# A change to a kernel

A Trainium2 kernel in raw Bass. Each change is traced through the code before it is run; then its result is given, and at the end why.

## The inputs

From the reference program:

~~~python
D_MODEL = 1024
BATCH = 1
SEQ = 256
DEPTH = 2
DEC_BATCH = 8
DEC_SEQ = 4
PAST_LEN = 1024
PAGE_SIZE = 128
N_EVEN = (DEPTH + 1) // 2
N_ODD = DEPTH // 2
EPS = 1e-6
D_A = D_MODEL // 2
CONV_A_WIDTH = 31
GDN_HEADS = 4
GDN_DK = 128
GDN_DV = 128
GDN_CONV = 4
GDN_CHUNK = 64
QKV_W = GDN_HEADS * (2 * GDN_DK + GDN_DV)
IN_AB = 2 * D_A + QKV_W + GDN_HEADS * GDN_DV + 2 * GDN_HEADS
C_PATTERNS = ((128, 1), (512, 4), (2048, 16))
N_GROUPS = len(C_PATTERNS)
C_HEADS = 8
C_HD = D_MODEL // C_HEADS
ROT_DIM = C_HD // 4
ROPE_THETA = 500000.0
ATT_BLOCK = 128
IN_C = 3 * N_GROUPS * C_HEADS * C_HD
PEER_HEADS = 8
N_KEYS = 128
N_EXPERTS = N_KEYS * N_KEYS
PEER_TOPK = 16
PEER_DKEY = 128
PEER_HALF = PEER_DKEY // 2
PEER_BLOCK = 128
PLE_DIM = 256
kernel_name = 'hybrid_conv_delta_dilated_peer_decode_step'
~~~

The reference program's inputs, by name, type and shape:

~~~text
x_prompt: float32 [1, 256, 1024]
x_sample: float32 [8, 4, 1024]
state_conv_a: float32 [1, 8, 30, 512]
state_conv_qkv: float32 [1, 8, 3, 1536]
state_delta: float32 [1, 8, 4, 128, 128]
cache_kv_w128: float32 [1, 8, 128, 2, 8, 128]
cache_kv_w512: float32 [1, 8, 512, 2, 8, 128]
cache_kv_w2048: float32 [1, 8, 1024, 2, 8, 128]
p_prompt: float32 [2, 1, 256, 256]
p_sample: float32 [2, 8, 4, 256]
norm_mix: float32 [2, 1024]
norm_ffn: float32 [2, 1024]
norm_ple: float32 [2, 1024]
norm_final: float32 [1024]
w_in_ab: float32 [1, 1024, 3080]
conv_a_w: float32 [1, 31, 512]
conv_a_b: float32 [1, 512]
ln_a_g: float32 [1, 512]
ln_a_b: float32 [1, 512]
conv_qkv_w: float32 [1, 4, 1536]
a_log: float32 [1, 4]
dt_bias: float32 [1, 4]
gdn_norm_g: float32 [1, 128]
w_out_ab: float32 [1, 1024, 1024]
w_in_c: float32 [1, 1024, 9216]
w_out_c: float32 [1, 1024, 1024]
peer_wq: float32 [2, 1024, 1024]
peer_keys: float32 [2, 8, 2, 128, 64]
peer_u: float32 [2, 16384, 1024]
peer_v: float32 [2, 16384, 1024]
ple_gate: float32 [2, 1024, 1024]
ple_proj: float32 [2, 256, 1024]
~~~

## The kernel

This version passes the check below. Parts that the changes do not touch are left out, as marked.

~~~python
from contextlib import ExitStack
import numpy as np
import concourse.bass as bass
from concourse import mybir
F32 = mybir.dt.float32
U32 = mybir.dt.uint32
ALU = mybir.AluOpType
ACT = mybir.ActivationFunctionType
AX_X = mybir.AxisListType.X
D = 1024
KC = D // 128
SEQ, DEC_B, DEC_T = 256, 8, 4
PAST = 1024
NS = DEC_B * DEC_T
NTOK = SEQ + NS
# ... lines 16 to 25 left out
PATTERNS = ((128, 1), (512, 4), (2048, 16))
NG, CH, HD = 3, 8, 128
# ... lines 28 to 30 left out
PH, NKEY, TOPK = 8, 128, 16
SLOTS = PH * TOPK
PLE = 256
ATT_SCALE = HD ** -0.5
class Chain:
    def __init__(self, eng, sem):
        self.eng, self.sem, self.n = eng, sem, 0
    def step(self, ins):
        self.n += 1
        ins.then_inc(self.sem, 1)
    def settle(self, lag=0):
        if self.n - lag > 0:
            self.eng.wait_ge(self.sem, self.n - lag)
    def __call__(self, ins):
        self.step(ins)
        self.settle()
class Phase:
# ... lines 48 to 55 left out
    def sb(self, name, shape, dt=F32):
        return self.ctx.enter_context(self.nc.sbuf_tensor(f"{self.name}_{name}", shape, dt))
    def ps(self, name, shape):
        return self.ctx.enter_context(self.nc.psum_tensor(f"{self.name}_{name}", shape, F32))
    def sem(self, name):
        self.sems.append(self.nc.alloc_semaphore(f"{self.name}_{name}"))
        return self.sems[-1]
def broadcast_rows(dram_row, n, parts=128):
    return bass.AP(tensor=dram_row.tensor, offset=dram_row.offset, ap=[[0, parts], [1, n]])
def over(ap, axis, n):
    pat = [list(p) for p in ap.ap]
    pat.insert(axis, [0, n])
    return bass.AP(tensor=ap.tensor, offset=ap.offset, ap=pat)
def shape_constants():
# ... lines 70 to 72 left out
    tok = np.concatenate([np.arange(SEQ), PAST + np.tile(np.arange(DEC_T), DEC_B), np.zeros(96)])
    inv = 1.0 / (np.float32(THETA) ** (np.arange(0, ROT, 2, dtype=np.float32) / np.float32(ROT)))
    ang = (tok.astype(np.float32)[:, None] * inv.astype(np.float32)[None, :]).astype(np.float32)
    cos, sin = np.cos(ang.astype(np.float64)), np.sin(ang.astype(np.float64))
    cc = np.concatenate([cos, cos, -sin, sin], 1)
    c["rope"] = cc.reshape(3, 128, 64).transpose(1, 0, 2).reshape(128, 192)
    c["four"] = np.tile(np.eye(32), (4, 1))
    c["iota"] = np.tile(np.arange(16.0), (128, 1))
    g = []
    for size in (CHUNK, DEC_T):
        same = i[:, None] // size == i[None, :] // size
        g += [same & (i[:, None] <= i[None, :]), same, same & (i[:, None] > i[None, :])]
    for lev in range(6):
        s = 1 << lev
        g.append((i[:, None] // (2 * s) == i[None, :] // (2 * s))
                 & (i[:, None] % (2 * s) >= s) & (i[None, :] % (2 * s) < s))
    c["gdn"] = np.stack([m.astype(float) for m in g], 1).reshape(128, -1)
    c["owner"] = np.repeat((i[:32, None] // DEC_T == np.arange(DEC_B)[None]).astype(float), 1, 1)
    c["owner"] = np.tile(c["owner"], (4, 1))
    m = np.full((128, 2, NG, SEQ), NEG)
    for it in range(2):
        rel = (it * 128 + i)[:, None] - np.arange(SEQ)[None]
        for gi, (win, dil) in enumerate(PATTERNS):
            m[:, it, gi][(rel >= 0) & (rel % dil == 0) & (rel // dil <= win // dil)] = 0
    c["band"] = m.reshape(128, -1)
    s = np.full((128, 2, 7 * 128 + 3 * NS), NEG)
    for p in range(128):
        b4, t = p // 32, p % DEC_T
# ... lines 101 to 112 stand in the diff
    with ExitStack() as ctx:
        P = Phase(nc, ctx, name)
        gain_b, sq, st = P.sb("gain", [128, D]), P.sb("sq", [128, 3, D]), P.sb("st", [128, 3, 3])
        pt = [P.ps(f"pt{t}", [128, KC * 128]) for t in range(3)] if hT is not None else None
        gain_in, mean_ready, root_ready, rows_ready, cols_ready, stored, steps = (
            P.sem(s) for s in ("gain_in", "mean_ready", "root_ready", "rows_ready", "cols_ready", "stored",
                               "dve_steps"))
        hT_done = P.sem("hT_done")
        with nc.Block() as block:
            @block.sync
            def _(sp):
                sp.dma_start(gain_b[:], broadcast_rows(gain, D)).then_inc(gain_in, 16)
                if out is not None:
                    for t, (o, p) in enumerate(TILES):
                        sp.wait_ge(rows_ready, t + 1)
                        sp.dma_start(out[t], h[0:p, t, :]).then_inc(stored, 16)
                    sp.wait_ge(stored, 48)
            @block.scalar
            def _(act):
                act.wait_ge(mean_ready, 1)
                nc.scalar.activation(st[:, :, 1], st[:, :, 0], ACT.Sqrt).then_inc(root_ready, 1)
                if hT is not None:
                    for t, (o, p) in enumerate(TILES):
                        act.wait_ge(cols_ready, t + 1)
                        nc.scalar.activation(
                            hT[:, :, o:o + p], pt[t][:, 0:KC * 128].rearrange("q (k c) -> q k c", k=KC)[:, :, 0:p],
                            ACT.Copy).then_inc(hT_done, 1)
            @block.vector
            def _(dve):
# ... lines 142 to 148 left out
                nc.vector.tensor_scalar(st[:, :, 0], st[:, :, 0], 1.0 / D, EPS, ALU.mult, ALU.add).then_inc(
# ... lines 150 to 157 left out
            if hT is not None:
                @block.tensor
                def _(pe):
                    for t, (o, p) in enumerate(TILES):
                        pe.wait_ge(rows_ready, t + 1)
                        for k in range(KC):
                            last = nc.tensor.transpose(pt[t][:, k * 128:k * 128 + p],
                                                       h[0:p, t, k * 128:(k + 1) * 128], K["ident"][0:p, 0:p])
                        last.then_inc(cols_ready, 1)
BANKS = 6
def linear_phase(nc, name, K, xT, w, kc, width, rows, consume, on="vector", ring=3, extra_sb=None,
# ... lines 169 to 171 left out
    with ExitStack() as ctx:
        P = Phase(nc, ctx, name)
# ... lines 174 to 176 left out
        w_in = [P.sem(f"w_in{r}") for r in range(ring)]
        product_ready, bank_free, steps = P.sem("product_ready"), P.sem("bank_free"), P.sem("steps")
# ... lines 179 to 183 left out
        with nc.Block() as block:
            @block.sync
            def _(sp):
                for c, (c0, n) in enumerate(chunks):
                    if c >= ring:
                        sp.wait_ge(product_ready, done_by[c - ring])
                    sp.dma_start(wt[:, c % ring, :, 0:n], wv[:, :, c0:c0 + n]).then_inc(w_in[c % ring], 16)
# ... lines 191 to 217 left out
def add_rows_phase(nc, name, K, xT, w):
    x = K["x"]
    def consume(eng, c, part, acc, ch, ex):
        o, p = TILES[part]
        cols = x[0:p, part, c * 512:(c + 1) * 512]
# ... lines 223 to 227 left out
    linear_phase(nc, name, K, xT, w, KC, width, False, consume, on="scalar")
def conv_phase(nc, name, K, T, zT, mixT, conv, cache_out):
    with ExitStack() as ctx:
        P = Phase(nc, ctx, name)
# ... lines 232 to 243 left out
        p_hist, p_w = P.ps("p_hist", [128, 1024]), P.ps("p_w", [128, 512])
# ... lines 245 to 247 left out
        dve_steps, tail_ready, tail_copied, stored = (
            P.sem(s) for s in ("dve_steps", "tail_ready", "tail_copied", "stored"))
# ... lines 250 to 252 left out
        mark = {}
        with nc.Block() as block:
            @block.vector
            def _(dve):
# ... lines 257 to 284 left out
                def conv_taps(taps, tiles, pad, smp, wt, acc, bias):
                    for k in range(taps):
                        for c in range(tiles):
                            for part in range(2):
                                if k:
                                    ch.settle(lag=2 * tiles - 1)
                                if part == 0:
                                    src, dst = pad[:, c, k:k + SEQ], acc[:, c, 0:SEQ]
                                else:
                                    src = smp[:, c, :, k:k + DEC_T]
                                    dst = acc[:, c, SEQ:].rearrange("p (b t) -> p b t", b=DEC_B)
# ... lines 296 to 337 left out
            def _(sp):
                st = T["state_conv_a"][0].rearrange("b r c -> (b r) c")
# ... lines 340 to 359 left out
            def _(pe):
# ... lines 361 to 383 left out
                for n in range(4):
                    pe.wait_ge(dve_steps, mark["sum", n])
                    pe.wait_ge(tail_copied, 4)
                    src = ca if n == 0 else tmp
                    for c in range(4):
                        dst = p_sum[:, 0:NTOK] if n < 2 else p_sum[:, c * 512:c * 512 + NTOK]
# ... lines 390 to 393 left out
            def _(act):
                nc.scalar.activation(zT[:, 4:8, :], zT[:, 4:8, :], ACT.Sigmoid).then_inc(sig_ready, 1)
                for r in range(4):
                    act.wait_ge(tail_ready, r + 1)
                    src = p_sum[0:62 if r == 0 else 35, r * 512:(r + 1) * 512]
                    dst = tail_a[:] if r == 0 else tail_q[:, (r - 1) * 512:r * 512]
# ... lines 400 to 405 left out
                for c in range(4):
                    nc.scalar.activation(mixT[:, c, :], ca[:, c, :], ACT.Silu, scale=wa[:, c, 32:33],
                                         bias=wa[:, c, 33:34]).then_inc(silu_ready, 1)
# ... lines 409 to 412 left out
def delta_phase(nc, name, K, T, hT, zT, conv, mixT, cache_out):
# ... lines 414 to 435 left out
    with ExitStack() as ctx:
        P = Phase(nc, ctx, name)
# ... lines 438 to 453 left out
        S, vn, vs = P.sb("S", [128, 4, 128]), P.sb("v_new", [128, 4, 128]), P.sb("v_new_s", [NS, 4, 128])
# ... lines 455 to 458 left out
        bank = [P.ps(f"bank{i}", [128, 512]) for i in range(8)]
        loaded, dve_steps, act_steps, stored = (P.sem(s) for s in ("loaded", "dve_steps", "act_steps", "stored"))
        turn = {"gates": P.sem("gate_turn"), "main": P.sem("main_turn")}
        turn.update({t: P.sem(f"tile{t}_turn") for t in range(3)})
        heads = [b[:].rearrange("q (h c) -> q h c", h=4) for b in bank]
        ident = K["ident"]
# ... lines 465 to 480 left out
        with nc.Block() as block:
# ... lines 482 to 621 left out
            def _(dve):
                ch = Chain(dve, dve_steps)
                V = nc.vector
                TT, TS, STT = V.tensor_tensor, V.tensor_scalar, V.scalar_tensor_tensor
# ... lines 626 to 748 left out
        P = Phase(nc, ctx, name)
        rows = P.sb("rows", [128, 2 * PH, 64])
# ... lines 751 to 754 left out
            def _(sp):
                sp.dma_start(rows[:], keys.rearrange("h c m k -> m (h c) k")).then_inc(loaded, 16)
            @block.tensor
            def _(pe):
                pe.wait_ge(loaded, 16)
                for h in range(PH):
                    last = nc.tensor.transpose(pt[:, h * 128:(h + 1) * 128], rows[:, 2 * h:2 * h + 2, :],
                                               K["ident"][:])
                last.then_inc(ready, 1)
            @block.scalar
            def _(act):
                act.wait_ge(ready, 1)
                nc.scalar.activation(keysT[:], pt[:].rearrange("p (h m) -> p h m", h=PH), ACT.Copy).then_inc(copied, 1)
# ... lines 768 to 778 left out
    before = {l: sum(halves[:i]) for i, l in enumerate(loops)}
# ... lines 780 to 785 left out
        P = Phase(nc, ctx, name)
        NH2 = 2 * PH
        iota = P.sb("iota", [128, 16])
        sc = P.sb("scores", [128, NH2, NKEY])
# ... lines 790 to 800 left out
        dots, weights = P.sb("dots", [128, 3, SLOTS]), P.sb("weights", [128, 3, SLOTS])
# ... lines 802 to 804 left out
        ps = [P.ps("scores_p", [128, NH2 * NKEY]), P.ps("scores_s", [128, 1024])]
# ... lines 806 to 808 left out
        consts_in, dve_steps, score_ready, exp_ready, gelu_ready, idx_copied, issued = (
            P.sem(n) for n in ("consts_in", "dve_steps", "score_ready", "exp_ready", "gelu_ready", "idx_copied",
                               "issued"))
# ... lines 812 to 817 left out
        mark = {}
# ... lines 819 to 943 left out
                def exps(g):
                    act.wait_ge(dve_steps, mark["exp", g])
                    A(be[:, g, 0:heads[g]], be[:, g, 0:heads[g]], ACT.Exp).then_inc(exp_ready, 1)
# ... lines 947 to 970 left out
                def scores(g):
                    o, p = TILES[g]
                    for n in range(2 * PH):
                        r = slice(n % 2 * 64, n % 2 * 64 + 64)
                        q, m = (slice(0, 128), n) if g < 2 else (slice(n // 4 * 32, n // 4 * 32 + 32), n % 4)
                        last = nc.tensor.matmul(score(g, m)[q, :], qT[r, n // 2, o:o + p], keysT[r, n // 2, :],
                                                start=True, stop=True)
                    last.then_inc(score_ready, 1)
# ... lines 979 to 1012 left out
            def _(sp):
                sp.dma_start(iota[:], T["c_iota"]).then_inc(consts_in, 16)
                sp.dma_start(four[:], T["c_four"]).then_inc(consts_in, 16)
                for q in range(4):
                    sp.dma_start(h_s[32 * q:32 * q + 32, :], h[0:NS, 2, :]).then_inc(consts_in, 16)
# ... lines 1018 to 1034 left out
def ple_phase(nc, name, K, T, layer):
    x, hT = K["x"], K["hT"]
    with ExitStack() as ctx:
        P = Phase(nc, ctx, name)
        pr, pT = P.sb("p_rows", [128, 3, PLE]), P.sb("pT", [128, 2, NTOK])
# ... lines 1040 to 1044 left out
        pt_ready, pT_ready, acc_ready, gate_ready, acc_free, dve_steps = (
# ... lines 1046 to 1049 left out
            def _(sp):
                sp.dma_start(pr[:, 0:2, :], T["p_prompt"][layer, 0].rearrange("(t p) d -> p t d", p=128)).then_inc(p_in, 16)
                sp.dma_start(pr[0:NS, 2, :], T["p_sample"][layer].rearrange("b t d -> (b t) d")).then_inc(p_in, 16)
                sp.dma_start(wp[:], T["ple_proj"][layer].rearrange("(k p) n -> p k n", p=128)).then_inc(wp_in, 16)
                for c in range(2):
                    sp.dma_start(wg[:, c, :, :], T["ple_gate"][layer].rearrange("(k p) n -> p k n", p=128)
                                 [:, :, c * 512:(c + 1) * 512]).then_inc(wg_in[c], 16)
# ... lines 1057 to 1094 left out
            def _(dve):
                ch = Chain(dve, dve_steps)
                for n, (c, t) in enumerate(jobs):
                    p = TILES[t][1]
                    dve.wait_ge(gate_ready, n + 1)
                    ch(nc.vector.tensor_tensor(sg[0:p, n % 2, :], sg[0:p, n % 2, :], acc[n % 2][0:p, 1, :], ALU.mult))
                    xs = x[0:p, t, c * 512:(c + 1) * 512]
                    nc.vector.tensor_tensor(xs, xs, sg[0:p, n % 2, :], ALU.add).then_inc(acc_free, 1)
def tail(nc, K, T, layer, phases=99, stop=99):
    h, hT = K["h"], K["hT"]
    norm_phase(nc, f"nf{layer}", K, T["norm_ffn"][layer:layer + 1, :], h, hT)
    with ExitStack() as ctx:
        P = Phase(nc, ctx, f"peer{layer}")
# ... lines 1108 to 1114 left out
def qkv_phase(nc, name, K, T, qP, kP, vP, qS, kS, vS, cache_out):
    hT = K["hT"]
# ... lines 1117 to 1123 left out
    with ExitStack() as ctx:
        P = Phase(nc, ctx, name)
        wt = P.sb("w", [128, WR, KC, 512])
        rope = P.sb("rope", [128, 3, 2, ROT])
        rows = P.sb("rows", [128, 4, 4, HD])
# ... lines 1129 to 1132 left out
        rope_in, product_ready, copied, dve_steps, roped, turned_ready, turned_out, stored = (
# ... lines 1134 to 1136 left out
        with nc.Block() as block:
            @block.sync
            def _(sp):
                sp.dma_start(rope[:], T["c_rope"].rearrange("p (t a r) -> p t a r", t=3, a=2)).then_inc(rope_in, 16)
                for c in range(chunks):
                    if c >= WR:
                        sp.wait_ge(product_ready, 3 * (c - WR + 1))
                    sp.dma_start(wt[:, c % WR, :, :], w[:, :, c * 512:(c + 1) * 512]).then_inc(w_in[c % WR], 16)
            @block.gpsimd
            def _(pool):
                n_out = 0
                for n, (c, t) in enumerate(jobs):
                    kind, gi, half = c // 6, c % 6 // 2, c % 2
# ... lines 1150 to 1152 left out
                    if kind == 1:
                        pool.wait_ge(roped, turned.index(n) + 1)
                        src = rows[0:p, turned.index(n) % 4, :, :]
                    else:
                        pool.wait_ge(copied, n + 1)
                        src = (vP[:, t] if t < 2 else vS[:])[:, gi, half * 4:half * 4 + 4, :]
# ... lines 1159 to 1175 left out
            def _(pe):
                def turn(m):
                    n = turned[m]
                    o, p = TILES[jobs[n][1]]
                    pe.wait_ge(roped, m + 1)
                    if m >= 4:
                        pe.wait_ge(turned_out, m - 3)
                    for h in range(4):
                        last = nc.tensor.transpose(pt[m % 4][:, h * 128:h * 128 + p], rows[0:p, m % 4, h, :],
                                                   K["ident"][0:p, 0:p])
                    last.then_inc(turned_ready, 1)
# ... lines 1187 to 1201 left out
            def _(act):
                for n, (c, t) in enumerate(jobs):
# ... lines 1204 to 1207 left out
                    gi, half = c % 6 // 2, c % 2
                    if c < 12:
# ... lines 1210 to 1213 left out
                        dst = rows[0:p, n % 4, :, :]
                    else:
                        dst = (vP[:, t] if t < 2 else vS[:])[:, gi, half * 4:half * 4 + 4, :]
# ... lines 1217 to 1230 left out
            def _(dve):
# ... lines 1232 to 1235 left out
                for m, n in enumerate(turned):
# ... lines 1237 to 1244 left out
                    V.tensor_tensor(rows[0:p, m % 4, :, 0:ROT], a, b, ALU.add).then_inc(roped, 1)
def prompt_attention_phase(nc, name, K, T, qT, kT, v, mixT):
    units = [(h, it) for it in range(2) for h in range(CH)]
    with ExitStack() as ctx:
        P = Phase(nc, ctx, name)
        band = P.sb("band", [128, 2, NG, SEQ])
        s, pT = P.sb("s", [128, 2, NG, SEQ]), P.sb("pT", [128, 2, NG * 2, 128])
        st = P.sb("stats", [128, 2, 4])
        ps = [P.ps(f"scores{b}", [128, 1024]) for b in range(2)]
        pp = P.ps("turned", [128, 1024])
        po = [P.ps(f"out{b}", [128, 512]) for b in range(2)]
        band_in, score_ready, dve_steps, max_ready, exp_ready, norm_ready, turned, copied, out_ready, out_done = (
            P.sem(x) for x in ("band_in", "score_ready", "dve_steps", "max_ready", "exp_ready", "norm_ready",
                               "turned", "copied", "out_ready", "out_done"))
        with nc.Block() as block:
            @block.sync
            def _(sp):
                sp.dma_start(band[:], T["c_band"].rearrange("p (t g n) -> p t g n", t=2, g=NG)).then_inc(band_in, 16)
            @block.tensor
            def _(pe):
                def scores(n):
                    h, it = units[n]
                    if n >= 2:
                        pe.wait_ge(max_ready, n - 1)
                    for gi in range(NG):
                        last = nc.tensor.matmul(ps[n % 2][:, gi * SEQ:gi * SEQ + 128 * (it + 1)],
                                                qT[:, gi * CH + h, it * 128:(it + 1) * 128],
                                                kT[:, gi * CH + h, 0:128 * (it + 1)], start=True, stop=True)
                    last.then_inc(score_ready, 1)
                scores(0)
                for n, (h, it) in enumerate(units):
                    if n + 1 < len(units):
                        scores(n + 1)
                    pe.wait_ge(norm_ready, n + 1)
# ... lines 1279 to 1286 left out
                    if n >= 2:
                        pe.wait_ge(out_done, n - 1)
# ... lines 1289 to 1292 left out
                    last.then_inc(out_ready, 1)
            @block.vector
            def _(dve):
# ... lines 1296 to 1298 left out
                for n, (h, it) in enumerate(units):
                    w = 128 * (it + 1)
                    sv = s[:, n % 2, :, 0:w]
                    dve.wait_ge(score_ready, n + 1)
                    if n >= 2:
                        dve.wait_ge(turned, n - 1)
                    ch(V.scalar_tensor_tensor(out=sv, in0=ps[n % 2][:, 0:NG * SEQ].rearrange("p (g n) -> p g n", g=NG)[:, :, 0:w],
                                              scalar=ATT_SCALE, in1=band[:, it, :, 0:w], op0=ALU.mult, op1=ALU.add))
                    ch(V.tensor_reduce(st[:, n % 2, 0:1], sv, mybir.AxisListType.XY, ALU.max))
                    V.tensor_scalar(st[:, n % 2, 1:2], st[:, n % 2, 0:1], -1.0, None, ALU.mult).then_inc(max_ready, 1)
                    dve.wait_ge(exp_ready, n + 1)
                    ch(V.reciprocal(st[:, n % 2, 3:4], st[:, n % 2, 2:3]))
                    V.tensor_scalar(sv, sv, st[:, n % 2, 3:4], None, ALU.mult).then_inc(norm_ready, 1)
            @block.scalar
            def _(act):
                for n, (h, it) in enumerate(units):
                    sv = s[:, n % 2, :, 0:128 * (it + 1)]
                    act.wait_ge(max_ready, n + 1)
                    nc.scalar.activation(sv, sv, ACT.Exp, bias=st[:, n % 2, 1:2], accum_out=st[:, n % 2, 2:3]
                                         ).then_inc(exp_ready, 1)
                    act.wait_ge(turned, n + 1)
                    src = pp[:, 0:NG * 256].rearrange("p (g j n) -> p g j n", g=NG, j=2)[:, :, 0:it + 1, :]
                    if n >= 2:
                        act.wait_ge(out_ready, n - 1)
                    nc.scalar.activation(pT[:, n % 2].rearrange("p (g j) n -> p g j n", j=2)[:, :, 0:it + 1, :], src,
                                         ACT.Copy).then_inc(copied, 1)
                    act.wait_ge(out_ready, n + 1)
# ... lines 1326 to 1508 stand in the diff
        ("conv_a_s", (1, DEC_B, 30, D_A)), ("conv_qkv_s", (1, DEC_B, 3, QKV_W)),
        ("delta_s", (1, DEC_B, GH, GD, GD)), ("kv0_s", (1, DEC_B, 128, 2, CH, HD)),
        ("kv1_s", (1, DEC_B, 512, 2, CH, HD)), ("kv2_s", (1, DEC_B, PAST + DEC_T, 2, CH, HD))]
def build(nc, T, phases=99):
    with ExitStack() as ctx:
        P = Phase(nc, ctx, "all", clears=False)
        K = {"x": P.sb("x", [128, 3, D]), "ident": P.sb("ident", [128, 128]), "h": P.sb("h", [128, 3, D]),
             "hT": P.sb("hT", [128, KC, NTOK])}
        x, h, hT = K["x"], K["h"], K["hT"]
        mixT = P.sb("mixT", [128, KC, NTOK])
        x_in = P.sem("x_in")
        with nc.Block() as block:
            @block.sync
            def _(sp):
                sp.dma_start(K["ident"][:], T["c_ident"]).then_inc(x_in, 16)
                sp.dma_start(x[:, 0:2, :], T["x_prompt"][0].rearrange("(t p) d -> p t d", p=128)).then_inc(x_in, 16)
                sp.dma_start(x[0:NS, 2, :], T["x_sample"].rearrange("b t d -> (b t) d")).then_inc(x_in, 16)
                sp.wait_ge(x_in, 48)
        cache_out = P.sem("cache_out")
        norm_phase(nc, "n0", K, T["norm_mix"][0:1, :], h, hT)
        if phases == 1: return dump(nc, T, h)
        with ExitStack() as c2:
            P0 = Phase(nc, c2, "l0")
            zT, conv = P0.sb("zT", [128, 24, NTOK]), P0.sb("conv", [128, 12, NTOK])
            columns_phase(nc, "ab", K, hT, T["w_in_ab"][0], IN_AB - 8, zT)
            conv_phase(nc, "cv", K, T, zT, mixT, conv, cache_out)
            delta_phase(nc, "gd", K, T, hT, zT, conv, mixT, cache_out)
# ... lines 1536 to 1540 left out
        with ExitStack() as c2:
            P1 = Phase(nc, c2, "l1")
            qS, kS = P1.sb("qS", [128, NG * CH, NS]), P1.sb("kS", [128, NG * CH, NS])
            vS = P1.sb("vS", [NS, NG, CH, HD])
# ... lines 1545 to 1557 left out
        with nc.Block() as block:
            @block.sync
            def _(sp):
                sp.wait_ge(cache_out, 16 * NG * DEC_B)
def roll_cache(eng, T, gi, cache_out, samples=range(DEC_B)):
    src, dst = T[f"cache_kv_w{PATTERNS[gi][0]}"][0], T[f"out_kv{gi}_s"][0]
    keep = dst.shape[1] - DEC_T
    drop = src.shape[1] - keep
    for b in samples:
        eng.dma_start(dst[b, 0:keep].rearrange("r k h e -> r (k h e)"),
                      src[b, drop:].rearrange("r k h e -> r (k h e)")).then_inc(cache_out, 16)
def dump(nc, T, x):
    with nc.semaphore("dbg") as s, nc.Block() as block:
        @block.sync
        def _(sp):
            sp.dma_start(T["dbg"][:, 0:2, :], x[:, 0:2, :]).then_inc(s, 16)
            sp.dma_start(T["dbg"][0:NS, 2, :], x[0:NS, 2, :]).then_inc(s, 16)
            sp.wait_ge(s, 32)
# ... lines 1576 to 1581 left out
    T = {k: nc.dram_tensor(f"in_{k}", a.shape, mybir.dt.from_np(a.dtype), kind="ExternalInput").ap()
         for k, a in arrays.items()}
# ... lines 1584 to 1588 left out
~~~

## The check

Each version is built for the chip and then run in the instruction-level simulator with its race detector on. The run must end, and the outputs must be finite and agree with the reference within bounds. A version can fail by a data race, a semaphore race, a deadlock, NaN or inf, wrong values, a read of memory that it has not written, or a refusal by the build. The simulator fills memory that was never written with NaN and refuses most reads of bytes that still belong to an earlier tile.

## Change 1, to the kernel above

~~~diff
--- before.py
+++ after.py
@@ -101,12 +101,13 @@
         for bb in range(2):
             b = bb * 4 + b4
             s[p, bb, t:128] = 0
-            s[p, bb, 128 * (1 + t):128 * (2 + t)] = 0
-            s[p, bb, 640 + 64 * t:640 + 64 * t + 64] = 0
+            for k in range(1, 7):
+                s[p, bb, 128 * k + 32 * t:128 * k + 32 * t + 32] = 0
             s[p, bb, 896 + b * DEC_T:896 + b * DEC_T + t + 1] = 0
             for gi in (1, 2):
                 s[p, bb, 896 + gi * NS + b * DEC_T + t] = 0
     c["samp"] = s.reshape(128, -1)
+    c["spread"] = (i[:NS, None] == np.arange(DEC_B * 128)[None] // 32).astype(float)
     return {k: np.ascontiguousarray(v, dtype=np.float32) for k, v in c.items()}
 def norm_phase(nc, name, K, gain, h, hT=None, out=None):
     x = K["x"]
@@ -1326,183 +1327,286 @@
                     nc.scalar.activation(mixT[:, h, it * 128:(it + 1) * 128], po[n % 2][:, 0:128], ACT.Copy
                                          ).then_inc(out_done, 1)
 def sample_attention_phase(nc, name, K, T, qS, kS, vS, mixT):
-    KT, NB, NEWK = 7, 4, 3
-    WID = KT * 128 + NEWK * NS
+    KT, NB, NT = 7, 4, 8
+    WID = KT * 128 + NG * NS
+    LOADS = 1 + 2 * DEC_T
     caches = [T["cache_kv_w128"][0], T["cache_kv_w512"][0], T["cache_kv_w2048"][0]]
+    h, hT = K["h"], K["hT"]
+    q_rows, out_rows = h[0:NS, 0:2, :], h[:, 2, :]
+    flat = hT[:].rearrange("p k n -> p (k n)")
+    v_new, spread = flat[0:NG * NS, 0:D], flat[0:NS, D:2 * D]
     def key_tiles(dst, b, kv):
         c0, c1, c2 = (c[b, :, kv, :, :].rearrange("r h e -> r (h e)") for c in caches)
-        c1 = c1.rearrange("(r t) c -> r t c", t=4)
-        c2 = c2.rearrange("(r t) c -> r t c", t=16)
-        out = [(dst[:, 0, :], c0), (dst[:, 1:5, :], c1)]
-        for half in range(2):
-            out.append((dst[half * 64:half * 64 + 64, 5:7, :],
-                        c2[:, half:half + 3:2, :]))
+        c1 = c1.rearrange("(m j t) c -> t m j c", j=4, t=PATTERNS[1][1])
+        c2 = c2.rearrange("(m j t) c -> t m j c", j=2, t=PATTERNS[2][1])
+        out = [(dst[:, 0, :], c0)]
+        for t in range(DEC_T):
+            rows = slice(32 * t, 32 * t + 32)
+            out += [(dst[rows, 1:5, :], c1[t]), (dst[rows, 5:7, :], c2[t])]
         return out
     with ExitStack() as ctx:
         P = Phase(nc, ctx, name)
         kc, vc = P.sb("k_rows", [128, 2, KT, D]), P.sb("v_rows", [128, 2, KT, D])
-        kTc = P.sb("k_cols", [128, 2, D])
+        kTc = P.sb("k_cols", [128, 2, 512])
         mask = P.sb("mask", [128, 2, WID])
-        sT, s = P.sb("sT", [128, KT + NEWK, 128]), P.sb("s", [128, D])
-        pT, st = P.sb("pT", [128, KT + NEWK, 128]), P.sb("stats", [128, 4])
-        p_kt = [P.ps(f"keys{b}", [128, 1024]) for b in range(2)]
-        p_sc = P.ps("scores", [128, 512])
+        sT, s = P.sb("sT", [128, 2, NT, 128]), P.sb("s", [128, WID])
+        dots = P.sb("dots", [128, 2, 6, CH])
+        pT, st = P.sb("pT", [128, NT, 128]), P.sb("stats", [128, 4])
+        p_q = [P.ps(f"q_spread{g}", [128, 1024]) for g in range(2)]
         p_w = P.ps("wide", [128, 1024])
-        mask_in, keys_ready, keys_copied, col_ready, col_copied = (
-            P.sem(x) for x in ("mask_in", "keys_ready", "keys_copied", "col_ready", "col_copied"))
+        p_row = [p_w, p_q[0]]
+        p_kt, p_sc = P.ps("keys", [128, 512]), P.ps("scores", [128, 512])
+        const_in, qrow_ready, q_ready, keys_ready, keys_copied, col_ready, col_copied, dots_copied = (
+            P.sem(x) for x in ("const_in", "qrow_ready", "q_ready", "keys_ready", "keys_copied", "col_ready",
+                               "col_copied", "dots_copied"))
         k_in, v_in = ([P.sem(f"{x}{i}") for i in range(2)] for x in ("k_in", "v_in"))
-        new_ready, new_copied, row_ready, dve_steps, max_ready, exp_ready, norm_ready = (
-            P.sem(x) for x in ("new_ready", "new_copied", "row_ready", "dve_steps", "max_ready", "exp_ready",
-                               "norm_ready"))
-        back_ready, back_copied, out_ready, out_done, wide_copied, cols_ready = (
-            P.sem(x) for x in ("back_ready", "back_copied", "out_ready", "out_done", "wide_copied", "cols_ready"))
-        span = lambda k: slice(k * 128, k * 128 + 128) if k < KT else slice(896 + (k - KT) * NS, 896 + (k - KT + 1) * NS)
+        vnew_in, new_ready, new_copied, row_ready, dve_steps, exp_ready = (
+            P.sem(x) for x in ("vnew_in", "new_ready", "new_copied", "row_ready", "dve_steps", "exp_ready"))
+        back_ready, back_copied, out_ready, out_done, cols_ready = (
+            P.sem(x) for x in ("back_ready", "back_copied", "out_ready", "out_done", "cols_ready"))
+        cols = lambda b: slice(b % NB * 32, b % NB * 32 + 32)
+        mark = {}
         with nc.Block() as block:
+            @block.vector
+            def _(dve):
+                ch = Chain(dve, dve_steps)
+                V = nc.vector
+                def dot_products(b):
+                    dve.wait_ge(k_in[b % 2], 16 * LOADS * (b // 2 + 1))
+                    for g, (lo, hi) in enumerate(((1, 5), (5, 7))):
+                        rows = kc[:, b % 2, lo:hi, :]
+                        dve.wait_ge(q_ready, 2 * b + g + 1)
+                        ch.step(V.tensor_tensor(rows, rows, over(p_q[g][:], 1, hi - lo), ALU.mult))
+                        mark["q_used", b, g] = ch.n
+                    if b >= 2:
+                        dve.wait_ge(dots_copied, b - 1)
+                    for g, (lo, hi) in enumerate(((1, 5), (5, 7))):
+                        ch.settle(lag=1)
+                        ch.step(V.tensor_reduce(dots[:, b % 2, lo - 1:hi - 1, :],
+                                                kc[:, b % 2, lo:hi, :].rearrange("p j (h e) -> p j h e", h=CH),
+                                                AX_X, ALU.add))
+                    mark["dots", b] = ch.n
+                def maximum(bb):
+                    dve.wait_ge(row_ready, bb + 1)
+                    ch(V.scalar_tensor_tensor(out=s[:], in0=p_row[bb][:, 0:WID], scalar=ATT_SCALE,
+                                              in1=mask[:, bb, :], op0=ALU.mult, op1=ALU.add))
+                    ch(V.tensor_reduce(st[:, 0:1], s[:], AX_X, ALU.max))
+                    ch.step(V.tensor_scalar(st[:, 1:2], st[:, 0:1], -1.0, None, ALU.mult))
+                    mark["max", bb] = ch.n
+                def normalize(bb):
+                    dve.wait_ge(exp_ready, bb + 1)
+                    ch(V.reciprocal(st[:, 3:4], st[:, 2:3]))
+                    ch.step(V.tensor_scalar(s[:], s[:], st[:, 3:4], None, ALU.mult))
+                    mark["norm", bb] = ch.n
+                def take_out(bb):
+                    dve.wait_ge(out_ready, NB * (bb + 1))
+                    if bb:
+                        dve.wait_ge(cols_ready, bb)
+                    ch.step(V.tensor_copy(out_rows, p_w[:]))
+                    mark["out", bb] = ch.n
+                dve.wait_ge(const_in, 32)
+                for g in range(2):
+                    dve.wait_ge(qrow_ready, g + 1)
+                    ch.step(V.tensor_copy(q_rows[:, g, :], p_q[g][0:NS, :]))
+                mark["q_rows"] = ch.n
+                for b in range(5):
+                    dot_products(b)
+                maximum(0)
+                dot_products(5)
+                normalize(0)
+                dot_products(6)
+                dot_products(7)
+                maximum(1)
+                normalize(1)
+                take_out(0)
+                take_out(1)
+            @block.tensor
+            def _(pe):
+                mm = nc.tensor.matmul
+                def sample(b):
+                    def turn(half):
+                        if b or half:
+                            pe.wait_ge(keys_copied, 2 * b + half)
+                        for h in range(4):
+                            e = slice((half * 4 + h) * 128, (half * 4 + h + 1) * 128)
+                            last = nc.tensor.transpose(p_kt[:, h * 128:(h + 1) * 128], kc[:, b % 2, 0, e],
+                                                       K["ident"][:])
+                        last.then_inc(keys_ready, 1)
+                    def spread_q(g):
+                        pe.wait_ge(dve_steps, mark["q_used", b - 1, g] if b else mark["q_rows"])
+                        for c in range(2):
+                            e = slice(c * 512, c * 512 + 512)
+                            last = mm(p_q[g][:, e], spread[:, b * 128:(b + 1) * 128], q_rows[:, g, e],
+                                      start=True, stop=True)
+                        last.then_inc(q_ready, 1)
+                    def scores(half):
+                        pe.wait_ge(keys_copied, 2 * b + half + 1)
+                        if half == 0 and b >= 2:
+                            pe.wait_ge(col_copied, b - 1)
+                        for h in range(4):
+                            hh = half * 4 + h
+                            last = mm(p_sc[:, b % 2 * 32 + hh * 4:b % 2 * 32 + hh * 4 + 4],
+                                      kTc[:, half, h * 128:(h + 1) * 128], qS[:, hh, 4 * b:4 * b + 4],
+                                      start=True, stop=True)
+                        last.then_inc(col_ready, 1)
+                    pe.wait_ge(k_in[b % 2], 16 * LOADS * (b // 2 + 1))
+                    turn(0)
+                    spread_q(0)
+                    turn(1)
+                    scores(0)
+                    spread_q(1)
+                    scores(1)
+                def new_rows(bb):
+                    if bb:
+                        pe.wait_ge(new_copied, bb)
+                    for gi in range(NG):
+                        for h in range(CH):
+                            q = qS[:, gi * CH + h, 16 * bb:16 * bb + 16].rearrange("e (b t) -> e b t", t=DEC_T)
+                            dst = p_sc[gi * NS:(gi + 1) * NS, 128:256].rearrange("j (b h t) -> j b h t", b=NB, h=CH)
+                            last = mm(dst[:, :, h, :], kS[:, gi * CH + h, :], q, start=True, stop=True)
+                    last.then_inc(new_ready, 1)
+                def to_rows(bb):
+                    pe.wait_ge(new_copied, bb + 1)
+                    pe.wait_ge(col_copied, NB * (bb + 1))
+                    pe.wait_ge(dots_copied, NB * (bb + 1))
+                    for k in range(NT):
+                        r = 128 if k < KT else NG * NS
+                        last = nc.tensor.transpose(p_row[bb][:, k * 128:k * 128 + r], sT[0:r, bb, k, :],
+                                                   K["ident"][0:r, 0:r])
+                    last.then_inc(row_ready, 1)
+                def weights_back(bb):
+                    pe.wait_ge(dve_steps, mark["norm", bb])
+                    for k in range(NT):
+                        r = 128 if k < KT else NG * NS
+                        last = nc.tensor.transpose(p_row[bb][0:r, k * 128:k * 128 + 128],
+                                                   s[:, k * 128:k * 128 + r], K["ident"][:])
+                    last.then_inc(back_ready, 1)
+                def values(b):
+                    pe.wait_ge(back_copied, b // NB + 1)
+                    pe.wait_ge(v_in[b % 2], 16 * LOADS * (b // 2 + 1))
+                    if b == NB:
+                        pe.wait_ge(dve_steps, mark["out", 0])
+                    for c in range(2):
+                        e = slice(c * 512, c * 512 + 512)
+                        for k in range(NT):
+                            l, r = ((pT[:, k, cols(b)], vc[:, b % 2, k, e]) if k < KT else
+                                    (pT[0:NG * NS, k, cols(b)], v_new[:, e]))
+                            last = mm(p_w[cols(b), e], l, r, start=(k == 0), stop=(k == NT - 1))
+                    last.then_inc(out_ready, 1)
+                def to_columns(bb):
+                    pe.wait_ge(dve_steps, mark["out", bb])
+                    if bb:
+                        pe.wait_ge(out_done, bb)
+                    for h in range(CH):
+                        last = nc.tensor.transpose(p_q[1][:, h * 128:(h + 1) * 128],
+                                                   out_rows[:, h * 128:(h + 1) * 128], K["ident"][:])
+                    last.then_inc(cols_ready, 1)
+                for g in range(2):
+                    for h in range(CH):
+                        last = nc.tensor.transpose(p_q[g][0:NS, h * 128:(h + 1) * 128], qS[:, (g + 1) * CH + h, :],
+                                                   K["ident"][:])
+                    last.then_inc(qrow_ready, 1)
+                pe.wait_ge(const_in, 32)
+                for b in range(4):
+                    sample(b)
+                new_rows(0)
+                sample(4)
+                to_rows(0)
+                sample(5)
+                sample(6)
+                weights_back(0)
+                pe.wait_ge(vnew_in, 16 * NG)
+                values(0)
+                sample(7)
+                values(1)
+                new_rows(1)
+                values(2)
+                to_rows(1)
+                values(3)
+                weights_back(1)
+                values(4)
+                to_columns(0)
+                for b in (5, 6, 7):
+                    values(b)
+                to_columns(1)
+            @block.scalar
+            def _(act):
+                A = nc.scalar.activation
+                def keys(b):
+                    for half in range(2):
+                        act.wait_ge(keys_ready, 2 * b + half + 1)
+                        if b:
+                            act.wait_ge(col_ready, 2 * b + half - 1)
+                        A(kTc[:, half, :], p_kt[:], ACT.Copy).then_inc(keys_copied, 1)
+                    act.wait_ge(col_ready, 2 * b + 2)
+                    A(sT[:, b // NB, 0, cols(b)], p_sc[:, b % 2 * 32:b % 2 * 32 + 32], ACT.Copy
+                      ).then_inc(col_copied, 1)
+                def take_dots(b):
+                    act.wait_ge(dve_steps, mark["dots", b])
+                    A(sT[:, b // NB, 1:KT, cols(b)].rearrange("p k (h t) -> p k h t", h=CH),
+                      over(dots[:, b % 2, :, :], 3, DEC_T), ACT.Copy).then_inc(dots_copied, 1)
+                def new_rows(bb):
+                    act.wait_ge(new_ready, bb + 1)
+                    A(sT[0:NG * NS, bb, KT, :], p_sc[0:NG * NS, 128:256], ACT.Copy).then_inc(new_copied, 1)
+                def exps(bb):
+                    act.wait_ge(dve_steps, mark["max", bb])
+                    A(s[:], s[:], ACT.Exp, bias=st[:, 1:2], accum_out=st[:, 2:3]).then_inc(exp_ready, 1)
+                def weights(bb):
+                    act.wait_ge(back_ready, bb + 1)
+                    if bb:
+                        act.wait_ge(out_ready, NB)
+                    A(pT[:, 0:KT, :], p_row[bb][:, 0:KT * 128].rearrange("p (k n) -> p k n", k=KT), ACT.Copy)
+                    A(pT[0:NG * NS, KT, :], p_row[bb][0:NG * NS, KT * 128:NT * 128], ACT.Copy
+                      ).then_inc(back_copied, 1)
+                def to_mix(bb):
+                    act.wait_ge(cols_ready, bb + 1)
+                    dst = mixT[:, :, SEQ + 16 * bb:SEQ + 16 * bb + 16].rearrange("e h (b t) -> e h b t", t=DEC_T)
+                    src = p_q[1][:].rearrange("e (g b h t) -> e g h b t", g=CH, b=NB, h=CH)
+                    for h in range(CH):
+                        last = A(dst[:, h], src[:, h, h], ACT.Copy)
+                    last.then_inc(out_done, 1)
+                keys(0)
+                for b in (1, 2, 3):
+                    keys(b)
+                    take_dots(b - 1)
+                new_rows(0)
+                keys(4)
+                take_dots(3)
+                keys(5)
+                take_dots(4)
+                exps(0)
+                keys(6)
+                take_dots(5)
+                weights(0)
+                keys(7)
+                take_dots(6)
+                new_rows(1)
+                take_dots(7)
+                exps(1)
+                weights(1)
+                to_mix(0)
+                to_mix(1)
             @block.sync
             def _(sp):
-                sp.dma_start(mask[:], T["c_samp"].rearrange("p (b n) -> p b n", b=2)).then_inc(mask_in, 16)
+                sp.dma_start(spread, T["c_spread"]).then_inc(const_in, 16)
+                sp.dma_start(mask[:], T["c_samp"].rearrange("p (b n) -> p b n", b=2)).then_inc(const_in, 16)
                 for b in range(DEC_B):
                     if b >= 2:
-                        sp.wait_ge(keys_ready, KT * (b - 1))
+                        sp.wait_ge(keys_ready, 2 * (b - 1))
+                        sp.wait_ge(dve_steps, mark["dots", b - 2])
                     for to, frm in key_tiles(kc[:, b % 2], b, 0):
                         sp.dma_start(to, frm).then_inc(k_in[b % 2], 16)
             @block.gpsimd
             def _(pool):
+                pool.wait_ge(k_in[0], 16 * LOADS)
+                for gi in range(NG):
+                    pool.dma_start(v_new[gi * NS:(gi + 1) * NS, :], vS[:, gi].rearrange("j h e -> j (h e)")
+                                   ).then_inc(vnew_in, 16)
                 for b in range(DEC_B):
                     if b >= 2:
                         pool.wait_ge(out_ready, b - 1)
                     for to, frm in key_tiles(vc[:, b % 2], b, 1):
                         pool.dma_start(to, frm).then_inc(v_in[b % 2], 16)
-            @block.tensor
-            def _(pe):
-                mm = nc.tensor.matmul
-                group = lambda k: 0 if k == 0 else (1 if k < 5 else 2)
-                tiles = [(b, k) for b in range(DEC_B) for k in range(KT)]
-                def turn(n):
-                    b, k = tiles[n]
-                    if k == 0:
-                        pe.wait_ge(k_in[b % 2], 64 * (b // 2 + 1))
-                    if n >= 2:
-                        pe.wait_ge(keys_copied, n - 1)
-                    if n == NB * KT + 1:
-                        pe.wait_ge(out_done, 1)
-                    for h in range(CH):
-                        last = nc.tensor.transpose(p_kt[n % 2][:, h * 128:(h + 1) * 128],
-                                                   kc[:, b % 2, k, h * 128:(h + 1) * 128], K["ident"][:])
-                    last.then_inc(keys_ready, 1)
-                turn(0)
-                for bb in range(2):
-                    for b in range(bb * NB, bb * NB + NB):
-                        for k in range(KT):
-                            n = b * KT + k
-                            if n + 1 < len(tiles):
-                                turn(n + 1)
-                            pe.wait_ge(keys_copied, n + 1)
-                            if n:
-                                pe.wait_ge(col_copied, n)
-                            if n == NB * KT:
-                                pe.wait_ge(new_copied, 1)
-                            for h in range(CH):
-                                q = qS[:, group(k) * CH + h, 4 * b:4 * b + 4]
-                                last = mm(p_sc[:, h * 4:h * 4 + 4], kTc[:, n % 2, h * 128:(h + 1) * 128], q,
-                                          start=True, stop=True)
-                            last.then_inc(col_ready, 1)
-                    pe.wait_ge(col_copied, (bb + 1) * NB * KT)
-                    for gi in range(NG):
-                        for h in range(CH):
-                            q = qS[:, gi * CH + h, 16 * bb:16 * bb + 16].rearrange("e (b t) -> e b t", t=4)
-                            dst = p_sc[0:NS, gi * 128:(gi + 1) * 128].rearrange("j (b h t) -> j b h t", b=4, h=CH)
-                            last = mm(dst[:, :, h, :], kS[:, gi * CH + h, :], q, start=True, stop=True)
-                    last.then_inc(new_ready, 1)
-                    pe.wait_ge(new_copied, bb + 1)
-                    if bb:
-                        pe.wait_ge(wide_copied, bb)
-                    for k in range(KT + NEWK):
-                        r = 128 if k < KT else NS
-                        last = nc.tensor.transpose(p_w[:, span(k)], sT[0:r, k, :], K["ident"][0:r, 0:r])
-                    last.then_inc(row_ready, 1)
-                    pe.wait_ge(norm_ready, bb + 1)
-                    for half in range(2):
-                        ks = range(0, 8) if half == 0 else range(8, KT + NEWK)
-                        if half:
-                            pe.wait_ge(back_copied, 2 * bb + 1)
-                        for k in ks:
-                            r = 128 if k < KT else NS
-                            last = nc.tensor.transpose(p_w[0:r, (k % 8) * 128:(k % 8) * 128 + 128], s[:, span(k)],
-                                                       K["ident"][:])
-                        last.then_inc(back_ready, 1)
-                    pe.wait_ge(back_copied, 2 * bb + 2)
-                    for b4 in range(NB):
-                        b = bb * NB + b4
-                        pe.wait_ge(v_in[b % 2], 64 * (b // 2 + 1))
-                        c = slice(b4 * 32, b4 * 32 + 32)
-                        for half in range(2):
-                            for k in range(KT + NEWK):
-                                cols = slice(half * 512, half * 512 + 512)
-                                if k < KT:
-                                    l, r = pT[:, k, c], vc[:, b % 2, k, cols]
-                                else:
-                                    l, r = pT[0:NS, k, c], vS[:, k - KT, half * 4:half * 4 + 4, :]
-                                last = mm(p_w[c, cols], l, r, start=(k == 0), stop=(k == KT + NEWK - 1))
-                        last.then_inc(out_ready, 1)
-                    pe.wait_ge(wide_copied, bb + 1)
-                    for h in range(CH):
-                        last = nc.tensor.transpose(p_kt[1][:, h * 128:(h + 1) * 128],
-                                                   s[:, h * 128:(h + 1) * 128], K["ident"][:])
-                    last.then_inc(cols_ready, 1)
-            @block.vector
-            def _(dve):
-                ch = Chain(dve, dve_steps)
-                V = nc.vector
-                dve.wait_ge(mask_in, 16)
-                for bb in range(2):
-                    for b in range(bb * NB, bb * NB + NB):
-                        for k in range(KT):
-                            n = b * KT + k
-                            dve.wait_ge(keys_ready, n + 1)
-                            if n >= 2:
-                                dve.wait_ge(col_ready, n - 1)
-                            V.tensor_copy(kTc[:, n % 2, :], p_kt[n % 2][:]).then_inc(keys_copied, 1)
-                    dve.wait_ge(row_ready, bb + 1)
-                    sw = s[:, 0:WID]
-                    ch(V.scalar_tensor_tensor(out=sw, in0=p_w[:, 0:WID], scalar=ATT_SCALE, in1=mask[:, bb, :],
-                                              op0=ALU.mult, op1=ALU.add))
-                    ch(V.tensor_reduce(st[:, 0:1], sw, AX_X, ALU.max))
-                    V.tensor_scalar(st[:, 1:2], st[:, 0:1], -1.0, None, ALU.mult).then_inc(max_ready, 1)
-                    dve.wait_ge(exp_ready, bb + 1)
-                    ch(V.reciprocal(st[:, 3:4], st[:, 2:3]))
-                    V.tensor_scalar(sw, sw, st[:, 3:4], None, ALU.mult).then_inc(norm_ready, 1)
-                    dve.wait_ge(out_ready, NB * (bb + 1))
-                    V.tensor_copy(s[:], p_w[:]).then_inc(wide_copied, 1)
-            @block.scalar
-            def _(act):
-                A = nc.scalar.activation
-                for bb in range(2):
-                    if bb:
-                        act.wait_ge(row_ready, bb)
-                    for b in range(bb * NB, bb * NB + NB):
-                        for k in range(KT):
-                            act.wait_ge(col_ready, b * KT + k + 1)
-                            A(sT[:, k, b % NB * 32:b % NB * 32 + 32], p_sc[:, 0:32], ACT.Copy).then_inc(col_copied, 1)
-                    act.wait_ge(new_ready, bb + 1)
-                    A(sT[0:NS, KT:, :], p_sc[0:NS, 0:NEWK * 128].rearrange("j (g n) -> j g n", g=NEWK), ACT.Copy
-                      ).then_inc(new_copied, 1)
-                    act.wait_ge(max_ready, bb + 1)
-                    A(s[:, 0:WID], s[:, 0:WID], ACT.Exp, bias=st[:, 1:2], accum_out=st[:, 2:3]).then_inc(exp_ready, 1)
-                    act.wait_ge(back_ready, 2 * bb + 1)
-                    if bb:
-                        act.wait_ge(out_ready, NB)
-                    A(pT[:, 0:KT, :], p_w[:, 0:KT * 128].rearrange("p (k n) -> p k n", k=KT), ACT.Copy)
-                    A(pT[0:NS, KT, :], p_w[0:NS, KT * 128:(KT + 1) * 128], ACT.Copy).then_inc(back_copied, 1)
-                    act.wait_ge(back_ready, 2 * bb + 2)
-                    A(pT[0:NS, KT + 1:, :], p_w[0:NS, 0:256].rearrange("p (k n) -> p k n", k=2), ACT.Copy
-                      ).then_inc(back_copied, 1)
-                    act.wait_ge(cols_ready, bb + 1)
-                    dst = mixT[:, :, SEQ + 16 * bb:SEQ + 16 * bb + 16].rearrange("e h (b t) -> e h b t", t=4)
-                    src = p_kt[1][:].rearrange("e (g b h t) -> e g h b t", g=CH, b=4, h=CH)
-                    for h in range(CH):
-                        last = A(dst[:, h], src[:, h, h], ACT.Copy)
-                    last.then_inc(out_done, 1)
 OUTS = [("y_p", (1, SEQ, D)), ("y_s", (DEC_B, DEC_T, D)), ("conv_a_p", (1, 1, 30, D_A)),
         ("conv_qkv_p", (1, 1, 3, QKV_W)), ("delta_p", (1, 1, GH, GD, GD)),
         ("kv0_p", (1, 1, 128, 2, CH, HD)), ("kv1_p", (1, 1, SEQ, 2, CH, HD)), ("kv2_p", (1, 1, SEQ, 2, CH, HD)),
~~~

### Trace

1. The hunks.
- Hunk 1: the `samp` mask opens columns `128*k+32*t` to `+32` for k = 1..6. New constant `spread` is [32, 1024].
- Hunk 2: `sample_attention_phase` is rewritten.
  - `key_tiles` makes 9 DMAs per sample.
  - `h` and `hT` are reused as `q_rows`, `out_rows`, `v_new` and `spread`.
  - PSUM holds `p_q[0..1]`, `p_w`, `p_kt` and `p_sc`.
  - `sT` is [128,2,8,128], and `dots` is new.
  - VectorE signals through `dve_steps` and `mark`.

2. Space, shapes and marks.
- PSUM takes 2+2+2+1+1 = 8 banks, which fits.
- In SBUF `sT` grows 3 KiB and `dots` adds 384 B, while `kTc` shrinks 4 KiB and `pT` 1 KiB. The net is smaller.
- `flat` has 8·288 = 2304 columns. `v_new` takes 0:1024 and `spread` takes 1024:2048, disjoint and in range.
- The vector block is traced first, so every `mark` exists when the others read it.
- The lines that turn constants into `T["c_spread"]` are left out.

3. DMA counts. `LOADS` = 9, and `key_tiles` returns 1 + 2·4 = 9 pairs.
- c1 has 512 rows = m·4·4, so m = 32. c2 has 1024 rows = m·2·16, so m = 32. Both match `rows`.
- Sample b waits for 144·(b//2+1) on `k_in[b%2]`.
- The reload for b waits on `keys_ready` ≥ 2(b−1) and `mark["dots", b-2]`, which cover both readers of the slot.
- `pool.wait_ge(k_in[0], 144)` asks for the full first batch, a value that stays met.

4. `dve_steps` by hand. The q copies are steps 1 and 2. Sample b (b ≤ 4) takes 3+4b to 6+4b.
- For b=0 the multiplies are 3 and 4. `settle(lag=1)` waits ≥3, then reduce 5 reads tiles 1:5. The next settle waits ≥4, then reduce 6 reads tiles 5:7. Both reads follow their multiply.
- `dot_products(4)` ends at 22. `maximum(0)` is 23–25 and sample 5 is 26–29. `normalize(0)` is 30–31 and samples 6 and 7 are 32–39.
- `maximum(1)` is 40–42, `normalize(1)` 43–44, and `take_out` 45 and 46.

5. `p_kt`, `kTc` and `p_q` during samples.
- `turn(half)` waits on `keys_copied` ≥ 2b+half, the previous copy out of the bank.
- The copy into `kTc[:, half]` waits on `col_ready` ≥ 2b+half−1, which is `scores(half)` of sample b−1.
- `spread_q(g)` waits for the previous multiply that read `p_q[g]`, or for step 2 when b=0.
- `to_rows(1)` writes `p_q[0]` behind `dots_copied` ≥ 8, which follows step 39 and so step 36, the last read.
- `to_columns(0)` writes `p_q[1]` behind step 45. These places close.

6. `p_sc` is [128, 512] fp32, one 2 KiB bank. Can TensorE write it while ScalarE reads it?
- The reader in `keys(b)` is `A(sT[...], p_sc[:, b % 2 * 32:b % 2 * 32 + 32], ACT.Copy).then_inc(col_copied, 1)`, behind `col_ready` ≥ 2b+2. It spans all 128 partitions.
- The writer is `scores(0)` of sample b+1, into the other 32 columns. Its waits are `keys_copied` ≥ 2(b+1)+1 and, for b+1 ≥ 2, `col_copied` ≥ b.
- For b=1 the column read raises `col_copied` to 2, while `scores(0)` of sample 2 asks only ≥1. That wait alone is one short for a bank guard.
- The other wait is `keys_copied` ≥ 5, raised by the first copy of `keys(2)`. On ScalarE that copy is issued after the column read of `keys(1)` and `take_dots(0)`.
- The Trainium skill, "PSUM — Partial Sum Buffer", states that the ScalarE queue is strict FIFO. The later copy's completion therefore comes behind the read.
- b=0 goes the same way through `keys_copied` ≥ 3, and b=6 through ≥ 15. This closes through queue order only.

7. `new_rows(0)` on TensorE comes directly after `sample(3)`.
- With bb = 0, `if bb:` skips the wait, so it has no wait at all.
- It issues 24 matmuls into `p_sc[0:96, 128:256]`, which is quadrants 0–2 of the same bank.
- The instruction before it is the last matmul of `scores(1)` for b=3, whose completion raises `col_ready` to 8.
- That increment releases ScalarE's `act.wait_ge(col_ready, 8)` in `keys(3)` and the read of `p_sc[:, 32:64]`.
- The last ScalarE event TensorE has waited on is `keys_copied` ≥ 8, which precedes that read. `col_copied` ≥ 4 is first asked for in `to_rows(0)`, later.
- In the other direction, the read waits on nothing from `new_rows`.
- The same PSUM page states that two engines on one bank and quadrant collide even at disjoint columns, and that guarding is by bank and quadrant, not by address.
- In the removed code, `pe.wait_ge(col_copied, (bb + 1) * NB * KT)` stood before these matmuls. It went with the removed block.
- The TensorE writes and the ScalarE read start from the same event and nothing orders them. This is a bank conflict.

8. The other `p_sc` pairs.
- ScalarE's `new_rows(0)` read precedes `keys(4)`, and `scores(0)` of sample 4 waits on `keys_copied` ≥ 9. That closes as in step 6.
- `new_rows(1)` waits only on `new_copied` ≥ 1. Before it, `values(0)` waited on `back_copied` ≥ 1, which precedes `keys(7)`. The column read of `keys(7)` is again unordered against those matmuls, with only `values(1)` between them in time. This is a second instance.

9. `p_w`, `s` and `pT`.
- `weights_back(0)` waits on step 31, after read 23.
- `values(0)` waits on `back_copied` ≥ 1, and `values(4)` on step 45.
- `maximum(1)` rewrites `s` behind `row_ready` ≥ 2. `to_rows(1)` follows `weights_back(0)` among in-order TensorE matmuls.
- `weights(1)` waits on `out_ready` ≥ 4 before it rewrites `pT`.
- `take_out(1)` waits on `cols_ready` ≥ 1. No gap shows here.

10. Is there a deadlock around sample 5?
- `dot_products(5)` needs `dots_copied` ≥ 4, and `take_dots(3)` precedes `keys(5)`.
- `to_rows(0)` needs `take_dots(3)`, which follows `keys(4)`, and `sample(4)` precedes `to_rows(0)`.
- `weights_back(0)` needs step 31. That needs `exps(0)`, which follows `keys(5)` and `take_dots(4)`, both reachable.
- `sample(6)` needs step 26 or 27 and the load behind step 22. `sample(7)` needs the load behind 29.
- `values(2)` needs its load behind `out_ready` ≥ 1. No cycle forms.

11. Values and operands.
- `spread` is 1 where row i equals column//32. For sample b, partition p gets q row 4b + p//32, matching row block t.
- Dots are copied to all t columns, and the mask keeps rows 32t to 32t+32 for query t.
- The new keys are stacked at partitions 0, 32 and 64, giving columns 896+gi·32 as the mask has them.
- Each multiply has one PSUM input, and matmul outputs stay within a bank.
- `q_rows`, `v_new`, `spread` and `out_rows` are each written before their first read.

12. Weighing. Counts, values and space hold, and no deadlock appears. The first fault met is step 7: unwaited `new_rows(0)` matmuls into the `p_sc` bank while `keys(3)` reads it. The missing order is structural and both sides start from one increment. Step 8 repeats it, and step 6 rests on queue order only. The forecast is a data race by PSUM bank conflict. It would pass only if the detector judged by bytes alone.

Verdict before the run: it fails with a data race (chance of passing: 17 in 100).

### Result

The version failed with a data race.

~~~text
PsumBankConflict: PSUM bank conflict (core 0): Activation READ(sa_scores) and the earlier PE WRITE(sa_scores) both use PSUM bank 7, partitions 0-31, and nothing orders them: the earlier instruction is PE instruction #2404 and engine Activation is only synchronized with PE instructions through #2396.
Prior Instruction I-7329 :  PE Matmult out=[dt.float32@sa_scores_set+156:[[512, 32], [32, 4], [1, 4]]] in=[dt.float32@l1_qS_set+224:[[768, 128], [1, 16]], dt.float32@l1_kS_set+224:[[768, 128], [1, 32]]] start_tensor_calc=True stop_tensor_calc=True tile_size=(128, 32) tile_position=(0, 0) 
Current Instruction I-7723 : ACT Activation wait:S[sa_col_ready]>=8 out=[dt.float32@sa_sT_set+96:[[2048, 128], [1, 32]]] in=[dt.float32@sa_scores_set+32:[[512, 128], [1, 32]], 0, 1, 0] func=ActivationFunctionType.Copy  update:S[sa_col_copied]++1
~~~

## Trying a fix

Step 7 found it: PE #2404 is the `h` = 7, `gi` = 0 matmul of `new_rows(0)` (column 156), and the Activation read at column 32 is `keys(3)`, synchronized only through #2396. Step 8's `new_rows(1)` repeats it; one `col_copied` wait cures both.

~~~diff
--- before.py
+++ after.py
@@ -1460,4 +1460,5 @@
                     if bb:
                         pe.wait_ge(new_copied, bb)
+                    pe.wait_ge(col_copied, NB * (bb + 1))
                     for gi in range(NG):
                         for h in range(CH):
~~~

`col_copied` reaches 4 after the read in `keys(3)` and 8 after that in `keys(7)`, so both `new_rows` calls start behind the last column read. Neither read needs anything later on TensorE: `col_ready` 8 and 16 are already issued, and `weights(0)` needs only `back_ready` 1, so no cycle forms. Step 6's pairs stay ordered by the ScalarE queue. The remaining risk is a later fault in values or shapes that this stop hid. Chance of passing: 86 in 100.

The patched version passed the check.

The run bears out the forecast: with the wait in place the version passes, and the check finds no further fault. It was checked in the simulator, not on a chip. The patch cures the fault, since both waits follow the reads themselves. It gives up only the overlap of `new_rows` with the column read of `keys(3)` or `keys(7)`. The `new_rows(1)` wait was not run alone.

## Why change 1 failed

The Trainium skill, "PSUM — Partial Sum Buffer", gives the rule: two engines on one bank and quadrant collide even at disjoint columns. If the two accesses overlap in time on a chip, the page reports error status 1004 and wrong data for colliding readers. Before the change, `pe.wait_ge(col_copied, (bb + 1) * NB * KT)` protected these matmuls.

The trace in hindsight. The forecast was right, and step 7 decided it. Step 10 is loose in "`sample(6)` needs step 26 or 27": `spread_q(0)` waits for 26 and `spread_q(1)` for 27, so it needs both; the no-cycle finding survives. Steps 7 and 12 are wrong that both sides start from one event or increment: `col_ready` 8 releases only the ScalarE read, while `new_rows(0)` waits for nothing and follows `scores(1)` in TensorE's queue. The missing order stands. Step 2 flagged the left-out `T["c_spread"]` lines; step 11 takes it that they carry `spread` unchanged, which the passing run supports. The message settles step 12's doubt: the detector judges these two accesses by bank and partitions, not bytes. Step 8's second instance was not run alone; the patched version lacks it, since the same wait asks `col_copied` ≥ 8 for bb = 1. The patched version keeps step 6's pairs as they were and passes, so the check accepts ScalarE's queue order there.

To carry over. When two engines access one PSUM bank and quadrant, even at different columns, check that one access is ordered behind the completion of the other, for instance by a wait on its own semaphore or on a later compute instruction of the same in-order queue. Check most closely the first trip, where a guard such as `if bb:` skips the wait, and any wait that went with a removed block.
